# Fused forward pass: mixer branches, FFN, retention, latent attention and PEER layers

A Trainium2 kernel in Tile, and a series of changes to it. Each change is traced through the code, then its result is given.

The kernel runs a 256-token, 1024-wide model through a gated mixer, an FFN, retention, latent attention and two PEER layers on one NeuronCore. Weights stream through the `wst` pool as `raw` tiles, and most are split into a high and a low F32R part, so that `mm3` or `tm_half` forms each product from three matmuls in PSUM. `lin_fm` produces feature-major results and `lin_tm` token-major results in the `bank` tiles, while the scalar and vector engines evacuate PSUM and normalize. Side work is written as generators in `bg`, which `pump` and `drain_bg` advance between matmul groups. Pools such as `mx`, `ff`, `rt` and `ml` are opened and closed in phases over the same SBUF, with Tile's dependencies and slot releases ordering the engines.

## The inputs

The reference program's inputs, by name, type and shape:

~~~text
x: float32 [1, 256, 1024]
p: float32 [1, 1, 256, 256]
g_mix_pre: float32 [1, 1024]
w_in: float32 [1, 1024, 8192]
w_sgu_s: float32 [1, 8, 128, 128]
b_sgu_s: float32 [1, 8, 128]
g_sgu_v: float32 [1, 1024]
b_sgu_v: float32 [1, 1024]
w_sgu_out: float32 [1, 1024, 1024]
w_dw: float32 [1, 31, 1, 1024]
b_dw: float32 [1, 1024]
g_conv_ln: float32 [1, 1024]
b_conv_ln: float32 [1, 1024]
w_conv_out: float32 [1, 1024, 1024]
w_pool: float32 [1, 4, 256, 256]
s_pool: float32 [1, 1024]
w_pool_out: float32 [1, 1024, 1024]
w_out: float32 [1, 1024, 1024]
g_mix_post: float32 [1, 1024]
g_ffn_pre: float32 [1, 1024]
w_ffn_in: float32 [1, 1024, 5632]
w_ffn_out: float32 [1, 2816, 1024]
g_ffn_post: float32 [1, 1024]
w_ple: float32 [1, 256, 1024]
w_ple_gate: float32 [1, 1024, 1024]
positions_2: int32 [1, 256]
ret_w_in_2: float32 [1, 1024, 6144]
ret_log1m_decay_2: float32 [1, 2, 4]
ret_gn_g_2: float32 [1, 2048]
ret_gn_b_2: float32 [1, 2048]
ret_w_out_2: float32 [1, 2048, 1024]
mla_w_in_2: float32 [1, 1024, 704]
mla_q_norm_2: float32 [1, 384]
mla_kv_norm_2: float32 [1, 256]
mla_w_uq_2: float32 [1, 384, 1536]
mla_w_ukv_2: float32 [1, 256, 2048]
mla_w_out_2: float32 [1, 1024, 1024]
peer_w_q_2: float32 [2, 1024, 2048]
peer_sub_keys_2: float32 [2, 8, 2, 128, 128]
peer_u_2: float32 [2, 16384, 1024]
peer_v_2: float32 [2, 16384, 1024]
ln_mix_g_2: float32 [2, 1024]
ln_mix_b_2: float32 [2, 1024]
ln_ffn_g_2: float32 [2, 1024]
ln_ffn_b_2: float32 [2, 1024]
~~~

## The kernel

This version passes the check below. Parts that the changes do not touch are left out, as marked.

~~~python
import math
from contextlib import ExitStack
import numpy as np
import concourse.bass as bass
import concourse.tile as tile
from concourse import mybir
from concourse._compat import with_exitstack
F32 = mybir.dt.float32
F32R = mybir.dt.float32r
F16 = mybir.dt.float16
I32 = mybir.dt.int32
U32 = mybir.dt.uint32
AF = mybir.ActivationFunctionType
ALU = mybir.AluOpType
AX = mybir.AxisListType
P = 128
T = 256
D = 1024
KD = D // P
EPS1 = 1e-6
EPS2 = 1e-5
ALPHA = 4.0 ** 0.25
NFF = 22
CONV_W = 31
WINDOWS = (2, 4, 8, 16)
PLAN = [
# ... lines 27 to 36 left out
VECS = [
# ... lines 38 to 42 left out
VOFF = {}
# ... lines 44 to 47 left out
NVEC = _o
CSTS = [("ident", 128), ("ones", 128), ("alphai", 128), ("invf", 1),
        ("invf64", 32)]
COFF = {}
# ... lines 52 to 55 left out
NCST = _o
TWO_PI = 2.0 * math.pi
# ... lines 58 to 60 left out
MAGIC = float(1.5 * 2.0 ** 23)
F4 = {("w_gate", i) for i in range(1, 22, 2)}
AHEAD = 2
BUD = {"w_conv": 1.25, "w_pin": 1.5, "w_u": 1.5, "w_v": 1.5, "w_gate": 2.4, "w_sgo": 0.9, "w_pgr": 0.0, "w_po": 0.9}
RAW = 4
MB = (0.6, 3.0)
F3 = 2
LK = 1
WRM = 24
WR0 = 17
HS = {"p_q0": 3, "p_q1": 3}
HA = (5,)
RSCH = ((1, 0, (0, 1, 2)), (2, 4, (4, 5, 6)), (3, 8, (8, 9, 10)))
SK = 6
GH = 1
@with_exitstack
def fused_kernel(ctx: ExitStack, tc: tile.TileContext, a: dict, out: bass.AP):
    nc = tc.nc
    ctx.enter_context(tc.manual_schedule())
    const = ctx.enter_context(tc.tile_pool(name="const", bufs=1))
    keep = ctx.enter_context(tc.tile_pool(name="keep", bufs=1))
    wst = ctx.enter_context(tc.tile_pool(name="wst", bufs=1))
    sm = ctx.enter_context(tc.tile_pool(name="sm", bufs=2))
    dram = ctx.enter_context(tc.tile_pool(name="dram", bufs=2, space=bass.MemoryType.DRAM))
    ps_big = ctx.enter_context(tc.tile_pool(name="ps_big", bufs=1, space=bass.MemoryType.PSUM))
    ps_mm = ctx.enter_context(tc.tile_pool(name="ps_mm", bufs=2, space=bass.MemoryType.PSUM))
    ps_ax = ctx.enter_context(tc.tile_pool(name="ps_ax", bufs=2, space=bass.MemoryType.PSUM))
    cst = const.tile([P, NCST], F32, name="cst")
    vec = const.tile([P, NVEC], F32, name="vec")
    io = const.tile([P, 384], F16, name="io")
    iota = io[:, 0:P]
    iota16 = io[:, P:384].rearrange("p (r k) -> p r k", r=16)
    idle = const.tile([P, 384], F16, name="idle")
    nc.vector.memset(idle, 1.0)
    eps_t = const.tile([P, 4], F32, name="eps_t")
    posc = const.tile([P, 2], I32, name="posc")
    def C(name, n=None):
        o = COFF[name]
        return cst[:, o:o + (n or dict(CSTS)[name])]
    def V(name, k):
        o = VOFF[name] + k
        return vec[:, o:o + 1]
    ident = C("ident")
    ones = C("ones")
    units = [(n, i, c) for n, cnt, c in PLAN for i in range(cnt)]
    raws, his, splits = {}, {}, {}
    st = {"dma": 0, "hi": 0, "split": 0, "use": 0, "credit": 0.0}
    bg = []
    def issue_dma(limit):
        while st["dma"] < min(limit, len(units)):
            j = st["dma"]
            n, i, c = units[j]
            r = wst.tile([P, 1024], F32, tag="raw", name=f"raw{j}", bufs=RAW)
# ... lines 114 to 116 left out
    def issue_hi(limit):
        while st["hi"] < min(limit, len(units)):
# ... lines 119 to 121 left out
            if (n, i) not in F4:
                hi = wst.tile([P, 1024], F32R, tag="whi", name=f"whi{j}", bufs=AHEAD + 1)
# ... lines 124 to 126 left out
    def issue_split(limit):
        while st["split"] < min(limit, len(units)):
# ... lines 129 to 134 left out
            else:
                hi = his.pop(j)
                lo = wst.tile([P, 1024], F32R, tag="wlo", name=f"wlo{j}", bufs=AHEAD + 1)
# ... lines 138 to 140 left out
            issue_dma(j + 1 + RAW)
    def pump(budget):
        if not bg:
            return
# ... lines 145 to 156 left out
    def drain_bg(*gens):
        gens = list(gens or bg)
        while gens:
            for g in list(gens):
                try:
                    next(g)
                except StopIteration:
                    gens.remove(g)
                    if g in bg:
                        bg.remove(g)
    def take(name, i):
# ... lines 168 to 171 left out
        return splits.pop(j)
    def weight(name, i, budget=0.0):
        issue_split(st["use"] + 1 + AHEAD)
        w = take(name, i)
        pump(budget)
        return w
    def run_ahead(n=AHEAD):
        issue_split(st["use"] + n)
    def bank(i):
        return ps_big.tile([P, 512], F32, tag=f"bank{i}", name=f"bank{i}")
    def mm3(ps, w, x, start, stop):
        nc.tensor.matmul(ps, w[0], x[0], start=start, stop=False, skip_group_check=True)
        nc.tensor.matmul(ps, w[0], x[1], start=False, stop=False, skip_group_check=True)
        nc.tensor.matmul(ps, w[1], x[0], start=False, stop=stop, skip_group_check=True)
# ... lines 186 to 191 left out
    def lin_fm(name, xhl, nk, nf, evac, k0=0, budget=0.0, head=0, produce=None, post=None, i0=0, f_base=0, x32=None):
        def x_of(k):
            return xhl[:, 0, k0 + k, :], xhl[:, 1, k0 + k, :]
        if head:
            ws = [take(name, i0 + i) for i in range(head)]
            pss = [bank(i)[:, :T] for i in range(head)]
            stages = produce if isinstance(produce, list) else [produce] if produce else []
            pipe = steps(stages, nk)
            for _ in range(len(stages) + 1 if stages else 0):
                next(pipe)
            for k in range(nk):
                next(pipe, None)
                s = slice(k * P, (k + 1) * P)
                for i in range(head):
                    if len(ws[i]) == 1:
                        nc.tensor.matmul(pss[i], ws[i][0][:, s], x32[:, k0 + k, :], start=(k == 0), stop=(k == nk - 1), skip_group_check=True)
                    else:
                        mm3(pss[i], (ws[i][0][:, s], ws[i][1][:, s]), x_of(k), k == 0, k == nk - 1)
                if post:
                    post(k)
                if k == HS.get(name, nk - 1):
                    run_ahead(1)
            if post:
                post(None)
        w = None
        for f in range(head, nf):
            ps = ps_mm.tile([P, 512], F32, tag="mm", name="lps")
            for k in range(nk):
                t = f * nk + k
                if t % 8 == 0:
                    w = weight(name, i0 + t // 8, budget)
                s = slice((t % 8) * P, (t % 8 + 1) * P)
                if len(w) == 1:
                    nc.tensor.matmul(ps[:, :T], w[0][:, s], x32[:, k0 + k, :], start=(k == 0), stop=(k == nk - 1), skip_group_check=True)
                else:
                    mm3(ps[:, :T], (w[0][:, s], w[1][:, s]), x_of(k), k == 0, k == nk - 1)
                if t % 8 == 7:
                    issue_hi(st["use"] + 1 + AHEAD)
            if head and f == head:
                if post:
                    post(-1)
                for i in range(head):
                    evac(f_base + i, pss[i])
            evac(f_base + f, ps[:, :T])
    def tm_half(w, ps, o, xh, xl, ncol, first, last):
        n = min(512, ncol - o)
        nc.tensor.matmul(ps[:, :n], xh, w[0][:, o:o + n], start=first, stop=False, skip_group_check=True)
        nc.tensor.matmul(ps[:, :n], xh, w[1][:, o:o + n], start=False, stop=False, skip_group_check=True)
        nc.tensor.matmul(ps[:, :n], xl, w[0][:, o:o + n], start=False, stop=last, skip_group_check=True)
    def keep_warm(n):
        ps = ax()
        for _ in range(n):
            nc.tensor.matmul(ps[:, 0:384], idle[:, 0:P], idle, start=True, stop=True, skip_group_check=True)
    def lin_tm(name, x_of, nk, ncol=1024, i0=0, budget=0.0, mid=None, after=None, psb=None, each=None, lead=0, warm=0):
        if psb is None:
            psb = [[bank(0), bank(1)], [bank(2), bank(3)]]
        for k in range(nk):
            w = take(name, i0 + k) if k < lead else weight(name, i0 + k, budget)
            if each:
                each(k)
            if mid and k == nk - 2:
                mid(psb)
            if after and k == nk - 1:
                table_ready()
            for b in range(2):
                xs = x_of(k, b)
                for h, ps in enumerate(psb[b]):
                    tm_half(w, ps, 512 * h, *xs, ncol, k == 0, k == nk - 1)
        if after:
            after(psb)
        if warm:
            keep_warm(warm)
        return psb
    def of_fm(xhl, k0=0):
        return lambda k, b: (xhl[:, 0, k0 + k, b * P:(b + 1) * P], xhl[:, 1, k0 + k, b * P:(b + 1) * P])
    def split_to(hi, lo, y):
        nc.scalar.activation(out=hi, in_=y, func=AF.Copy)
        nc.vector.tensor_tensor(out=lo, in0=y, in1=hi.bitcast(F32), op=ALU.subtract)
    def small(tag, n, dt=F32):
        return sm.tile([P, 8], dt, tag=tag, name=tag)[:, :n]
# ... lines 272 to 281 left out
    def table_ready(func=AF.Sqrt):
        nc.scalar.activation(out=small("rt", 1), in_=eps_t[:, 0:1], func=func)
    def rstd_root(v, scale, eps, ahead=False):
        s, x = small("nm", 2), small("rx", 2)
        i = 0 if eps == EPS1 else 1
# ... lines 287 to 291 left out
    def recip_root(s, x, n):
# ... lines 293 to 297 left out
        return y
    def ln_coeffs(rows, eps, root=False, ahead=False):
        return coeffs_of(ln_stats(rows), eps, root, ahead)
    def ln_stats(rows):
        bs = sm.tile([P, 2, 2, 6], F32, tag="bs", name="bs")
        mv = sm.tile([P, 2, 2], F32, tag="mv", name="mv")
# ... lines 304 to 308 left out
        return mv
    def coeffs_of(mv, eps, root=False, ahead=False):
        x, nm = small("rx", 2), small("nm", 2)
        if root:
# ... lines 313 to 318 left out
    def rms_coeff(rows, n, eps, junk):
        ss, x = sm.tile([P, 2, 2], F32, tag="ss", name="ss"), small("rx2", 2)
# ... lines 321 to 328 left out
    def transposes(src, k, ps):
        for b in range(2):
            nc.tensor.transpose(ps[:, b * P:(b + 1) * P], src[:, b, k * P:(k + 1) * P], ident)
    def ax():
        return ps_ax.tile([P, 512], F32, tag="ax", name="ax")
    def diags(r, pool):
        dgs = []
        for b in range(2):
            dg = pool.tile([P, P], F32, tag="dg", name="dg", bufs=2)
# ... lines 338 to 340 left out
    def spread(dgs, dst):
        ps = ax()
        for b in range(2):
            nc.tensor.matmul(ps[:, b * P:(b + 1) * P], ones, dgs[b], start=True, stop=True, skip_group_check=True)
        nc.vector.tensor_copy(out=dst, in_=ps[:, :T])
    def add_alpha_h(psb, h):
        for k in range(KD):
            for b in range(2):
                nc.tensor.matmul(psb[b][k // 4][:, (k % 4) * P:(k % 4 + 1) * P], h[:, k, b * P:(b + 1) * P], C("alphai"),
                                 start=False, stop=False, skip_group_check=True)
    def new_hl():
        return keep.tile([P, 2, KD, T], F32R, tag="hl", name="hl")
    def spill(h):
        d = dram.tile([P, KD, T], F32, tag="hsp", name="hsp")
        nc.gpsimd.dma_start(out=d, in_=h)
        return d
    class LnTail:
        def __init__(self, y, g, b_, h, hl):
            self.y, self.g, self.b_, self.h, self.hl = y, g, b_, h, hl
        def after(self, psb):
            r, nm = ln_coeffs(psb, EPS2, root=True, ahead=True)
            for h in range(2):
                s_ = slice(512 * h, 512 * h + 512)
                nc.vector.tensor_scalar(out=self.y[:, 1, s_], in0=psb[1][h], scalar1=r[:, 1:2], scalar2=nm[:, 1:2], op0=ALU.mult, op1=ALU.add)
                nc.scalar.activation(out=self.y[:, 0, s_], in_=psb[0][h], func=AF.Identity, scale=r[:, 0:1], bias=nm[:, 0:1])
        def rows(self, k):
            ps = ax()
            transposes(self.y, k, ps)
            nc.scalar.activation(out=self.h[:, k, :], in_=ps[:, :T], func=AF.Identity, scale=V(self.g, k), bias=V(self.b_, k))
# ... lines 370 to 375 left out
    def sincos(ang, sn, cs, pool, n, c1=0.9, c2=1.2):
        k = pool.tile([P, n], F32, tag="sck", name="sck")
# ... lines 378 to 393 left out
    TB = ExitStack()
    tb = TB.enter_context(tc.tile_pool(name="tb", bufs=1))
    sn = tb.tile([P, T], F32, name="sn")
    cs = tb.tile([P, T], F32, name="cs")
    B1 = ExitStack()
    b1 = B1.enter_context(tc.tile_pool(name="b1", bufs=1))
    xT = b1.tile([P, KD, T], F32, tag="xT", name="xT")
    bA = b1.tile([P, T], F32, tag="bA", name="bA")
    MX = ExitStack()
    mx = MX.enter_context(tc.tile_pool(name="mx", bufs=1))
    gates = mx.tile([P, 24, T], F32, tag="gates", name="gates")
    SG = ExitStack()
# ... lines 406 to 412 left out
    def sq_sum(x, pool, tag="sq"):
        sq = pool.tile([P, T], F32, tag=tag, name="sq", bufs=2)
        nc.scalar.activation(out=sq, in_=x, func=AF.Square)
        return sq
    def sq_mm(sq, k, ssp):
        for b in range(2):
            nc.tensor.matmul(ssp[:, b:b + 1], sq[:, b * P:(b + 1) * P], ones[:, 0:1], start=(k == 0 and b == 0), stop=(k == KD - 1),
                             skip_group_check=True)
    def rms_of(ssp, n, eps, root=False):
        if root:
            return rstd_root(ssp[:, 0:2], 1.0 / n, eps)
# ... lines 424 to 442 left out
    hn32 = mx.tile([P, KD, T], F32, tag="hn32", name="hn32")
    def pr_x(k):
        nc.vector.scalar_tensor_tensor(out=hn32[:, k, :], in0=xT[:, k, :], scalar=V("g_mix_pre", k), in1=bA, op0=ALU.mult, op1=ALU.mult)
        nc.scalar.activation(out=hl[:, 0, k, :], in_=hn32[:, k, :], func=AF.Copy)
    def pr_x2(k):
        nc.vector.tensor_tensor(out=hl[:, 1, k, :], in0=hn32[:, k, :], in1=hl[:, 0, k, :].bitcast(F32), op=ALU.subtract)
    PADC = CONV_W - 1
    cin = mx.tile([P, KD, PADC + T], F32, tag="cin", name="cin")
    nc.gpsimd.memset(cin[:, :, 0:PADC], 0.0)
    acc = mx.tile([P, KD, T], F32, tag="cacc", name="cacc")
    held = {}
    ready = {"c": 0, "a": 0}
    def tmp(pool, name):
        return pool.tile([P, T], F32, tag="sig", name=name, bufs=2)
# ... lines 457 to 478 left out
    acct = mx.tile([P, 2, 2, 512], F32, tag="cacct", name="acct")
    def conv_stats():
        bs = sm.tile([P, 32], F32, tag="cbs", name="cbs", bufs=1)[:, 0:24].rearrange("p (b g s) -> p b g s", b=2, g=2)
# ... lines 482 to 494 left out
        mv = sm.tile([P, 2, 2], F32, tag="mv", name="mv")
# ... lines 496 to 506 left out
    sg = SG.enter_context(tc.tile_pool(name="sg", bufs=1))
    band = sg.tile([P, 4, 384], F32, name="band")
    nc.sync.dma_start(out=band, in_=a["band"])
    wsT = sg.tile([P, 8, P], F32, name="wsT")
# ... lines 511 to 513 left out
    bsr = sg.tile([P, 8, P], F32, name="bsr")
    nc.sync.dma_start(out=bsr, in_=a["b_s"])
    pin = sg.tile([P, 2, 1024], F32, name="pin")
# ... lines 517 to 520 left out
    u = mx.tile([P, KD, T], F32, tag="u", name="u")
    def ev_u(f, ps):
        nc.scalar.activation(out=u[:, f, :], in_=ps, func=AF.Gelu_apprx_tanh)
    lin_fm("w_u", hl, KD, 8, ev_u, budget=BUD["w_u"])
    psb = lin_tm("w_v", of_fm(hl), KD, budget=BUD["w_v"])
    v = mx.tile([P, 2, 1024], F32, tag="v", name="v")
# ... lines 527 to 529 left out
    hl2 = mx.tile([P, 2, KD, T], F32R, tag="hl2", name="hl2")
# ... lines 531 to 560 left out
    def ev_gate(f, ps):
        nc.scalar.activation(out=gates[:, f, :], in_=ps, func=AF.Sigmoid)
    lin_fm("w_gate", hl, KD, 24, ev_gate, budget=BUD["w_gate"], x32=hn32)
    drain_bg(g_sgu)
    def mk_branch(gi, first, last=None):
        def ev(f, ps):
            if first and f == 0:
                held["m"] = mx.tile([P, KD, T], F32, tag="v", name="merged")
            merged = held["m"]
            if first:
                nc.vector.tensor_tensor(out=merged[:, f, :], in0=ps, in1=gates[:, gi * 8 + f, :], op=ALU.mult)
                return
            t = tmp(mx, "brt")
            nc.vector.tensor_tensor(out=t, in0=ps, in1=gates[:, gi * 8 + f, :], op=ALU.mult)
            nc.vector.tensor_tensor(out=merged[:, f, :], in0=merged[:, f, :], in1=t, op=ALU.add)
            if last is not None and f > 0:
                late(f - 1)
        return ev
    def late(f):
        split_to(hl5[:, 0, f, :], hl5[:, 1, f, :], held["m"][:, f, :])
    hl3 = keep.tile([P, 2, KD, T], F32R, tag="hl", name="hl3")
    br_s = mk_branch(0, True)
    def ev_sgo(f, ps):
        br_s(f, ps)
        p2 = ax()
        s_ = slice(f * P, (f + 1) * P)
        nc.tensor.matmul(p2[:, 0:T], pin[:, 0, s_], band[:, f // 2, 0:T], start=True, stop=False, skip_group_check=True)
        nc.tensor.matmul(p2[:, P:T], pin[:, 1, s_], band[:, f // 2, T:T + P], start=False, stop=True, skip_group_check=True)
        nc.scalar.activation(out=hl3[:, 0, f, :], in_=p2[:, :T], func=AF.Copy)
        nc.vector.tensor_tensor(out=hl3[:, 1, f, :], in0=p2[:, :T], in1=hl3[:, 0, f, :].bitcast(F32), op=ALU.subtract)
    lin_fm("w_sgo", hl2, KD, 8, ev_sgo, budget=BUD["w_sgo"])
    hl4 = mx.tile([P, 2, KD, T], F32R, tag="hl2", name="hl4")
    def ev_pgr(c, ps):
        nc.scalar.activation(out=hl4[:, 0, c, :], in_=ps, func=AF.Copy, scale=V("s_pool", c))
        nc.vector.scalar_tensor_tensor(out=hl4[:, 1, c, :], in0=ps, scalar=V("s_pool", c), in1=hl4[:, 0, c, :].bitcast(F32),
                                       op0=ALU.mult, op1=ALU.subtract)
    for gi in range(4):
        for f in range(2):
            c = 2 * gi + f
            gp = bank(c % 4)[:, :T]
            for k in range(2):
                t = gi * 4 + f * 2 + k
                if t % 8 == 0:
                    w = weight("w_pgr", t // 8, BUD["w_pgr"])
                s = slice((t % 8) * P, (t % 8 + 1) * P)
                mm3(gp, (w[0][:, s], w[1][:, s]), (hl3[:, 0, 2 * gi + k, :], hl3[:, 1, 2 * gi + k, :]), k == 0, k == 1)
            ev_pgr(c, gp)
    SG.close()
    table_ready()
    lin_fm("w_po", hl4, KD, 8, mk_branch(2, False), budget=BUD["w_po"])
    drain_bg()
    hl3 = keep.tile([P, 2, KD, T], F32R, tag="hl", name="hl3b")
    cvt = {}
    def pr_conv1(c):
        ps = ax()
        transposes(acct[:, c // 4], c % 4, ps)
        t = cvt[c] = hn32[:, c, :]
        nc.scalar.activation(out=t, in_=ps[:, :T], func=AF.Silu, scale=V("g_conv", c), bias=V("b_conv", c))
    def pr_conv2(c):
        split_to(hl3[:, 0, c, :], hl3[:, 1, c, :], cvt.pop(c))
    hl5 = mx.tile([P, 2, KD, T], F32R, tag="hl2", name="hl5")
    lin_fm("w_co", hl3, KD, 8, mk_branch(1, False, last=hl5), head=2, produce=[pr_conv1, pr_conv2])
    late(KD - 1)
    class RmsTail:
        def __init__(self, y, junk, g, h_in, h_out):
            self.y, self.junk, self.g, self.h_in, self.h_out = y, junk, g, h_in, h_out
        def after(self, psb):
            r = rms_coeff(psb, D, EPS1, self.junk)
            for h in range(2):
                s_ = slice(512 * h, 512 * h + 512)
                nc.vector.tensor_scalar(out=self.y[:, 1, s_], in0=psb[1][h], scalar1=r[:, 1:2], scalar2=None, op0=ALU.mult)
                nc.scalar.activation(out=self.y[:, 0, s_], in_=psb[0][h], func=AF.Copy, scale=r[:, 0:1])
# ... lines 633 to 637 left out
    h1 = b1.tile([P, KD, T], F32, tag="h1", name="h1")
    y1 = mx.tile([P, 2, 1024], F32, tag="u", name="y1")
    junk = mx.tile([P, 512], F32, tag="cin", name="junk")
# ... lines 641 to 645 left out
    def pr_ffn(k):
        nc.scalar.activation(out=hl[:, 0, k, :], in_=h1[:, k, :], func=AF.Copy, scale=V("g_ffn_pre", k))
        nc.vector.scalar_tensor_tensor(out=hl[:, 1, k, :], in0=h1[:, k, :], scalar=V("g_ffn_pre", k), in1=hl[:, 0, k, :].bitcast(F32),
                                       op0=ALU.mult, op1=ALU.subtract)
        sqs[k] = sq_sum(h1[:, k, :], b1)
    FF = ExitStack()
# ... lines 652 to 665 left out
    def ev_ff(f, ps):
        if "p" not in ff_box:
            MX.close()
            ff_box["p"] = FF.enter_context(tc.tile_pool(name="ff", bufs=1))
            ff_box["fhl"] = ff_box["p"].tile([P, 2, NFF, T], F32R, name="fhl")
        ff, fhl = ff_box["p"], ff_box["fhl"]
        j = f // 2
        t = ff.tile([P, T], F32, tag="ft", name="ft", bufs=3)
        nc.vector.tensor_tensor(out=t, in0=ps, in1=bA, op=ALU.mult)
        if f % 2 == 0:
            s = ff.tile([P, T], F32, tag="fs", name="fs", bufs=2)
# ... lines 677 to 684 left out
    def ff_lo(j):
        fhl = ff_box["fhl"]
        nc.vector.tensor_tensor(out=fhl[:, 1, j, :], in0=held.pop("ft"), in1=fhl[:, 0, j, :].bitcast(F32), op=ALU.subtract)
# ... lines 688 to 690 left out
    def tables():
        posi = ff.tile([P, T], I32, name="posi")
        nc.gpsimd.dma_start(out=posi, in_=a["pos"])
        rfb = ff.tile([P, 2, 2 * T], F32, name="rfb")
        nc.gpsimd.dma_start(out=rfb, in_=a["rfb"].rearrange("p (a b) -> p a b", a=2))
        ang = ff.tile([P, T], F32, name="ang")
        yield None
        yield None
        nc.vector.tensor_copy(out=ang, in_=posi)
        nc.vector.tensor_scalar(out=ang, in0=ang, scalar1=C("invf"), scalar2=None, op0=ALU.mult)
        yield 0.6
        yield from sincos(ang, sn, cs, ff, T)
        lg, le, lu, lc = (ff.tile([P, 8], F32, name=x) for x in ("lg", "le", "lu", "lc"))
        o = VOFF["lgd"]
        nc.scalar.activation(out=le, in_=vec[:, o:o + 8], func=AF.Exp)
        yield None
        nc.vector.tensor_scalar(out=lu, in0=le, scalar1=-1.0, scalar2=1.0, op0=ALU.mult, op1=ALU.add)
        yield None
        nc.scalar.activation(out=lg, in_=lu, func=AF.Ln)
        nc.vector.tensor_scalar(out=lc, in0=lu, scalar1=-1.0, scalar2=1.0, op0=ALU.mult, op1=ALU.add)
        nc.vector.tensor_tensor(out=lc, in0=lc, in1=le, op=ALU.subtract)
        nc.vector.reciprocal(out=lu, in_=lu)
        nc.vector.tensor_tensor(out=lc, in0=lc, in1=lu, op=ALU.mult)
        yield 1.0
        nc.vector.tensor_tensor(out=lg, in0=lg, in1=lc, op=ALU.add)
        dct = {}
        for hd in range(5):
            if hd > 0:
                nc.scalar.activation(out=decay[:, hd - 1, :], in_=dct.pop(hd - 1), func=AF.Exp)
            if hd < 4:
                t = dct[hd] = ff.tile([P, 2 * T], F32, tag="dct", name="dct", bufs=2)
                nc.vector.tensor_scalar(out=t, in0=rfb[:, 1, :], scalar1=lg[:, 4 + hd:5 + hd], scalar2=None, op0=ALU.mult)
                nc.vector.scalar_tensor_tensor(out=t, in0=rfb[:, 0, :], scalar=lg[:, hd:hd + 1], in1=t, op0=ALU.mult, op1=ALU.add)
            yield 1.2
    decay = tb.tile([P, 4, 2 * T], F32, tag="decay", name="decay")
    bg.append(tables())
    pT = ff.tile([P, 2, T], F32, name="pT")
    ff.tile([P, 240], F32, name="gap1")
    phl = ff.tile([P, 2, 2, T], F32R, name="phl")
    nc.gpsimd.dma_start(out=pT, in_=a["pT"])
    def split_p():
        yield None
        yield None
        split_to(phl[:, 0], phl[:, 1], pT)
        yield 0.6
    bg.append(split_p())
    h2 = b1.tile([P, KD, T], F32, tag="xT", name="h2")
    y2 = ff.tile([P, 2, 1024], F32, name="y2")
    junk2 = ff.tile([P, 512], F32, name="junk2")
# ... lines 740 to 742 left out
    pple = ff.tile([P, KD, T], F32, name="pple")
    pps = [p_.tile([P, 512], F32, tag=t, name="pps") for p_, t in ((ps_ax, "ax"), (ps_mm, "mm")) for _ in range(2)]
    def ev_ple(i):
        nc.scalar.activation(out=pple[:, 2 * i:2 * i + 2, :].rearrange("p a t -> p (a t)"), in_=pps[i], func=AF.Copy)
    for f in range(8):
        for k in range(2):
            t = 2 * f + k
            if t % 8 == 0:
# ... lines 751 to 753 left out
                w = weight("w_ple", t // 8)
            s = slice((t % 8) * P, (t % 8 + 1) * P)
            mm3(pps[f // 2][:, (f % 2) * T:(f % 2 + 1) * T], (w[0][:, s], w[1][:, s]), (phl[:, 0, k, :], phl[:, 1, k, :]), k == 0, k == 1)
    ev_ple(2)
    ev_ple(3)
    ff.tile([P, 224], F32, name="gap2")
    hlp = ff.tile([P, 2, KD, T], F32R, name="hlp")
    def pr_h2(k):
        if k == SK:
            table_ready(AF.Sigmoid)
        split_to(hlp[:, 0, k, :], hlp[:, 1, k, :], h2[:, k, :])
    h3 = b1.tile([P, KD, T], F32, tag="h1", name="h3")
    hl = new_hl()
    def ev_pleg(f, ps):
        t = ff.tile([P, T], F32, tag="ft", name="plt", bufs=3)
# ... lines 769 to 778 left out
    RT = ExitStack()
    rt = RT.enter_context(tc.tile_pool(name="rt", bufs=1))
    hm = rt.tile([P, KD, T], F32, name="hm")
    qr = rt.tile([P, 8, T], F32, name="qr")
    kr = rt.tile([P, 8, T], F32, name="kr")
    def ev_qk(f, ps):
        t = rt.tile([P, T], F32, tag="qkx", name="qkx", bufs=4)
# ... lines 786 to 791 left out
        m = rt.tile([P, T], F32, tag="qkm", name="qkm", bufs=2)
# ... lines 793 to 795 left out
        m = rt.tile([P, T], F32, tag="qkm", name="qkm", bufs=2)
# ... lines 797 to 800 left out
    vr = rt.tile([P, 2, 2048], F32, name="vr")
    S = rt.tile([P, 4, 2, T], F32, name="S")
    sil = rt.tile([P, 16, T], F32, name="sil")
    yhl = rt.tile([P, 2, 16, T], F32R, name="yhl")
    hre = rt.tile([P, KD, T], F32, name="hre")
    nc.gpsimd.dma_start(out=hre, in_=hsp)
    yns, yps, yts = {}, {}, {}
    def ret_y(hd, pss):
        yps[hd] = pss
        for b in range(2):
            for mb in range(2):
                nc.tensor.matmul(pss[b], S[:, hd, mb, b * P:(b + 1) * P], vr[:, mb, hd * 512:(hd + 1) * 512], start=(mb == 0), stop=(mb == 1))
    def ret_n(hd, step):
# ... lines 814 to 817 left out
        else:
            r, nm = yns[hd]
            pss = yps.pop(hd)
            yn = yns[hd] = rt.tile([P, 2, 512], F32, tag="yn", name="yn", bufs=2)
            nc.scalar.activation(out=yn[:, 0, :], in_=pss[0], func=AF.Identity, scale=r[:, 0:1], bias=nm[:, 0:1])
            nc.vector.tensor_scalar(out=yn[:, 1, :], in0=pss[1], scalar1=r[:, 1:2], scalar2=nm[:, 1:2], op0=ALU.mult, op1=ALU.add)
    def ret_t(f):
        if f < 16:
            ps = ax()
            transposes(yns[f // 4], f % 4, ps)
            t = yts[f] = rt.tile([P, T], F32, tag="qkx", name="yt", bufs=4)
# ... lines 829 to 867 left out
    yl = rt.tile([P, 2, 1024], F32, name="yl")
# ... lines 869 to 871 left out
    NCAND = 80
    NEG = -3.0e38
    def peer(layer, hl, lt, hm, scope, after_of, mid_of=None, beside_v=()):
        keys_p = ExitStack()
        scores = {}
        QS = ExitStack()
        box = {}
        done = {"u": 0, "t": 0, "s": 0}
        def open_x():
# ... lines 881 to 883 left out
            PE = ExitStack()
            pb = PE.enter_context(tc.tile_pool(name=f"pb{layer}", bufs=1))
            box["PE"] = PE
            X = box["X"] = pb.tile([P, P, T], F32, name="X")
            box["pp"] = PE.enter_context(tc.tile_pool(name=f"pp{layer}", bufs=1))
# ... lines 889 to 903 left out
        def ev_q(f, ps):
# ... lines 905 to 908 left out
            q = pp.tile([P, T], F32, tag=("o1", "ohh", "ohl")[f % 3], name="q", bufs=2)
# ... lines 910 to 924 left out
        def topk():
            pp, sc, cv = box["pp"], box["sc"], box["cv"]
            i1h, i2h, gh, gl = (pp.tile([P, T, 2], F16, name=n) for n in ("i1h", "i2h", "gh", "gl"))
            box.update(i1h=i1h, i2h=i2h, gh=gh, gl=gl)
            def twice(x):
                return x.unsqueeze(2).to_broadcast([P, x.shape[-1], 2])
# ... lines 931 to 953 left out
            for b in range(2):
# ... lines 955 to 962 left out
                ts = pp.tile([P, 8, 16], F32, tag="ts", name="ts")
                tp = pp.tile([P, 8, 16], U32, tag="tp", name="tp")
                for h0 in range(0, 8, 2):
                    cws = [pp.tile([P, NCAND], F32, tag="cw", name="cw", bufs=2) for _ in range(2)]
                    hds = list(zip((h0, h0 + 1), cws))
                    for hd, cw in hds:
                        nc.vector.max(out=ts[:, hd, 0:8], in_=cv[:, hd, :])
                    for hd, cw in hds:
                        nc.vector.max_index(out=tp[:, hd, 0:8], in_max=ts[:, hd, 0:8], in_values=cv[:, hd, :])
                    for hd, cw in hds:
                        nc.vector.match_replace(out=cw, in_to_replace=ts[:, hd, 0:8], in_values=cv[:, hd, :], imm_value=NEG)
                    if h0 in (0, 4):
                        c = h0 // 4
                        nc.scalar.activation(out=big[2 * c], in_=tiv[:, :, c, :].unsqueeze(3).to_broadcast(B16), func=AF.Copy)
                    yield 0.9
                    for hd, cw in hds:
                        nc.vector.max(out=ts[:, hd, 8:16], in_=cw)
                    for hd, cw in hds:
# ... lines 981 to 983 left out
                row, col = (pp.tile([P, 8, 16], I32, tag=t, name=t) for t in ("row", "col"))
                r1, r2, m, e = (pp.tile([P, 8, 16], F16, tag=t, name=t) for t in ("r1", "r2", "rm", "re"))
# ... lines 986 to 997 left out
                ei = [pp.tile([P, 8, 16], F32, tag=t, name=n) for t, n in (("row", "ei1"), ("col", "ei2"))]
# ... lines 999 to 1040 left out
        NG = T // 4
        SC = 1.0 / 4096.0
        gst = {"oh": 0, "mm": 0, "ev": 0}
        ohs, gps = {}, {}
        def g_onehot():
            n = gst["oh"]
            o1, oh_, ol = (pp.tile([P, 4, P], F16, tag=t, name=t, bufs=2) for t in ("o1", "ohh", "ohl"))
            o2 = pp.tile([P, 4, P], F16, tag="o2", name="o2", bufs=1)
            ts_ = slice(4 * n, 4 * n + 4)
            H = [P, 4, P // 2, 2]
            def halves(x):
                return x.rearrange("p t (i c) -> p t i c", c=2)
            def bc(x):
                return x[:, ts_, :].unsqueeze(2).to_broadcast(H)
# ... lines 1055 to 1083 left out
        def finish(e, more, beside=None):
# ... lines 1085 to 1089 left out
            if td > 0:
                gl_ = pp.tile([P, T], F32, tag="gel", name="gel", bufs=2)
# ... lines 1092 to 1101 left out
        for e in range(P):
            w = take(f"p_u{layer}", e)
            ps = bank(e % 4) if e < P - 4 else ps_mm.tile([P, 512], F32, tag="mm", name="ups")
# ... lines 1105 to 1135 left out
        h_ = keep.tile([P, KD, T], F32, tag="hl", name="hre")
        nc.gpsimd.dma_start(out=h_, in_=box["hsp"])
        cs_ = {}
        def prep(e):
            if e >= P or e in cs_:
                return
            ch = pp.tile([P, T], F32R, tag="o1", name="ch", bufs=2)
            cl = pp.tile([P, T], F32R, tag="ohh", name="cl", bufs=2)
# ... lines 1144 to 1146 left out
        last = {}
        def each(k):
            if k == 64 and mid_of:
                mid_of(X)
            prep(k + 1)
        def x_of(k, b):
            ch, cl = cs_[k]
            return ch[:, b * P:(b + 1) * P], cl[:, b * P:(b + 1) * P]
        def mid(psb):
            add_alpha_h(psb, h_)
            last["after"] = after_of(X)
        bg.extend(beside_v)
        lin_tm(f"p_v{layer}", x_of, P, each=each, mid=mid, budget=0.6, after=lambda psb: last["after"](psb), warm=0 if layer else WRM)
        return box["PE"], X
    hl2_box = {}
    def after0(X):
# ... lines 1163 to 1166 left out
        hl2_box["lt"] = LnTail(y, "lf_g0", "lf_b0", hm_, hl_)
        hl2_box["hl"], hl2_box["hm"] = hl_, hm_
        return hl2_box["lt"].after
    sc2 = keep.tile([P, 144], F32, name="sc2")[:, 0:128].rearrange("p (a b o f) -> p a b o f", a=2, b=2, o=1)
    sn2, cs2 = sc2[:, 0], sc2[:, 1]
    def angles():
        nc.gpsimd.dma_start(out=posc, in_=a["posc"])
        posf = eps_t[:, 2:4]
        ang = keep.tile([P, 64], F32, name="angm")
        for _ in range(16):
            yield None
        nc.vector.tensor_copy(out=posf, in_=posc)
        for b in range(2):
            nc.vector.tensor_scalar(out=ang[:, b * 32:(b + 1) * 32], in0=C("invf64"), scalar1=posf[:, b:b + 1], scalar2=None, op0=ALU.mult)
        yield 2.5
        yield from sincos(ang, sn2.rearrange("p b o f -> p (b o f)"), cs2.rearrange("p b o f -> p (b o f)"), keep, 64, 2.5, 2.5)
    PE0, X = peer(0, hl, lt, hm, [RT, TB], after0, beside_v=[angles()])
    lt, hl, hm = hl2_box["lt"], hl2_box["hl"], hl2_box["hm"]
    pipe = steps([lt.rows, lt.split], KD)
    def x_of_m(k, b):
        if b == 0:
            for _ in range(1 if k else 4):
                next(pipe, None)
        return of_fm(hl)(k, b)
    psb = lin_tm("m_in", x_of_m, KD, ncol=704, lead=2)
    hsp = spill(hm)
    PE0.close()
    ML = ExitStack()
    ml = ML.enter_context(tc.tile_pool(name="ml", bufs=1))
    hm = ml.tile([P, KD, T], F32, name="hm")
    cqk = ml.tile([P, 2, 640], F32, name="cqk")
    kvr = ml.tile([P, 2, 320], F32, name="kvr")
    for b in range(2):
        nc.vector.tensor_copy(out=cqk[:, b, 0:384], in_=psb[b][0][:, 0:384])
    for b in range(2):
        nc.scalar.activation(out=kvr[:, b, 0:128], in_=psb[b][0][:, 384:512], func=AF.Copy)
        nc.scalar.activation(out=kvr[:, b, 128:320], in_=psb[b][1][:, 0:192], func=AF.Copy)
    ml.tile([P, 112], F32, name="gap3")
    cqhl = ml.tile([P, 2, 5, T], F32R, name="cqhl")
    def cq_t(k):
        ps = ax()
        transposes(cqk, k, ps)
        g = V("q_norm", k) if k < 3 else V("kv_norm", k - 3)
        nc.scalar.activation(out=cqhl[:, 0, k, :], in_=ps[:, :T], func=AF.Copy, scale=g)
        nc.vector.scalar_tensor_tensor(out=cqhl[:, 1, k, :], in0=ps[:, :T], scalar=g, in1=cqhl[:, 0, k, :].bitcast(F32),
                                       op0=ALU.mult, op1=ALU.subtract)
    for k in range(3):
        cq_t(k)
    mjunk = ml.tile([P, 512], F32, name="mjunk")
    rqs = ml.tile([P, 16], F32, name="rqs")[:, 0:2]
    SCL = 192.0 ** -0.5
    ss, x4 = small("ss4", 4), small("x4", 4)
    def lat_norm(k):
        if k == 0:
            for b in range(2):
                nc.scalar.activation(out=mjunk[:, 0:256], in_=kvr[:, b, 0:256], func=AF.Square, accum_out=ss[:, b:b + 1])
            for b in range(2):
                nc.scalar.activation(out=mjunk[:, 0:384], in_=cqk[:, b, 0:384], func=AF.Square, accum_out=ss[:, 2 + b:3 + b])
        if k == LK:
            for o, n in ((0, 256), (2, 384)):
                nc.vector.tensor_scalar(out=x4[:, o:o + 2], in0=ss[:, o:o + 2], scalar1=1.0 / n, scalar2=EPS2, op0=ALU.mult, op1=ALU.add)
            nc.scalar.activation(out=ss, in_=x4, func=AF.Sqrt)
            r = recip_root(ss, x4, 4)
            for b in range(2):
                nc.vector.tensor_scalar(out=cqk[:, b, 384:640], in0=kvr[:, b, 0:256], scalar1=r[:, b:b + 1], scalar2=None, op0=ALU.mult)
            nc.vector.tensor_scalar(out=rqs, in0=r[:, 2:4], scalar1=SCL, scalar2=None, op0=ALU.mult)
    psq = [bank(0), bank(1)]
    lin_tm("m_uqr", of_fm(cqhl), 3, ncol=512, psb=[[x] for x in psq], each=lat_norm)
    kro = ml.tile([P, 2, 2, 64], F32, name="kro")
    qro = ml.tile([P, 2, 8, 64], F32, name="qro")
    krT = ml.tile([P, T], F32, name="krT")
    qrT = ml.tile([P, 4, T], F32, name="qrT")
    qnT = ml.tile([P, 8, T], F32, name="qnT")
    knT = ml.tile([P, 8, T], F32, name="knT")
    def rope_tm(src, dst, c, s, tmp, cost):
        x1, x2 = src[:, :, 0:32], src[:, :, 32:64]
        for (p1, p2, o, op) in ((c, s, 0, ALU.subtract), (s, c, 32, ALU.add)):
            t = tmp()
            nc.vector.tensor_tensor(out=dst[:, :, o:o + 32], in0=x1, in1=p1, op=ALU.mult)
            nc.vector.tensor_tensor(out=t, in0=x2, in1=p2, op=ALU.mult)
            nc.vector.tensor_tensor(out=dst[:, :, o:o + 32], in0=dst[:, :, o:o + 32], in1=t, op=op)
            yield cost
    def ropes():
        def tmp(n):
            return lambda: ml.tile([P, 8, 32], F32, tag="ropet", name="ropet", bufs=2)[:, :n, :]
        yield from rope_tm(kvr[:, :, 256:320], kro[:, :, 0, :], cs2[:, :, 0, :], sn2[:, :, 0, :], tmp(2), 0.4)
        nc.vector.tensor_copy(out=kro[:, :, 1, :], in_=kro[:, :, 0, :])
        for b in range(2):
            c, s = (x[:, b, :, :].to_broadcast([P, 8, 32]) for x in (cs2, sn2))
            yield from rope_tm(psq[b].rearrange("p (h f) -> p h f", h=8), qro[:, b], c, s, tmp(8), 1.0)
        yield None
        ps = ax()
        transposes(kro.rearrange("p b c f -> p b (c f)"), 0, ps)
        nc.scalar.activation(out=krT, in_=ps[:, :T], func=AF.Copy)
        for k in range(4):
            ps = ax()
            transposes(qro.rearrange("p b h f -> p b (h f)"), k, ps)
            nc.scalar.activation(out=qrT[:, k, :], in_=ps[:, :T], func=AF.Copy)
            if k % 2:
                yield 1.0
    def ev_q(f, ps):
        if f in (F3, F3 + 1):
            cq_t(3 if f == F3 else 4)
        nc.scalar.activation(out=qnT[:, f, :], in_=ps, func=AF.Copy)
    def ev_k(f, ps):
        nc.scalar.activation(out=knT[:, f, :], in_=ps, func=AF.Copy)
    bg.append(ropes())
    lin_fm("m_uqn", cqhl, 3, 8, ev_q, budget=MB[0])
    lin_fm("m_kn", cqhl, 2, 8, ev_k, k0=3, budget=MB[1])
    drain_bg()
    hre = ml.tile([P, KD, T], F32, name="hre")
    nc.gpsimd.dma_start(out=hre, in_=hsp)
    vm = ml.tile([P, 2, 1024], F32, name="vm")
    ohl = ml.tile([P, 2, 8, T], F32R, name="ohl")
    pr_t, pt_t = {}, {}
    def att_scores(hd):
        pr = ml.tile([P, 2, T], F32, tag="pr", name="pr", bufs=2)
        rs = slice(64 * (hd % 2), 64 * (hd % 2) + 64)
        ps = ps_mm.tile([P, 512], F32, tag="mm", name="aps")
        for b in range(2):
            o = ps[:, b * T:(b + 1) * T]
            qs = slice(b * P, (b + 1) * P)
            nc.tensor.matmul(o, qnT[:, hd, qs], knT[:, hd, :], start=True, stop=False, skip_group_check=True)
            nc.tensor.matmul(o, qrT[rs, hd // 2, qs], krT[rs, :], start=False, stop=True, skip_group_check=True)
        mxv, sv = small("mxv", 2), small("sv", 2)
        nc.vector.tensor_reduce(out=mxv, in_=ps.rearrange("p (b k) -> p b k", b=2), axis=AX.X, op=ALU.max)
        nc.vector.scalar_tensor_tensor(out=mxv, in0=mxv, scalar=-1.0, in1=rqs, op0=ALU.mult, op1=ALU.mult)
        for b in range(2):
            nc.scalar.activation(out=pr[:, b, :], in_=ps[:, b * T:(b + 1) * T], func=AF.Exp, scale=rqs[:, b:b + 1], bias=mxv[:, b:b + 1],
                                 accum_out=sv[:, b:b + 1])
        nc.vector.reciprocal(out=sv, in_=sv)
        for b in range(2):
            nc.vector.tensor_scalar(out=pr[:, b, :], in0=pr[:, b, :], scalar1=sv[:, b:b + 1], scalar2=None, op0=ALU.mult)
        pr_t[hd] = pr
    def att_trans(hd):
        pr = pr_t.pop(hd)
        pt = ml.tile([P, 2, T], F32, tag="pt", name="pt", bufs=2)
# ... lines 1304 to 1335 left out
    yl = ml.tile([P, 2, 1024], F32, name="yl")
# ... lines 1337 to 1339 left out
    def gb_of(X):
        return X.rearrange("p a b -> p (a b)")[:, 2048:4096].rearrange("p (b f) -> p b f", b=2)
    def mid1(X):
        nc.gpsimd.dma_start(out=gb_of(X), in_=a["gb_last"])
    def after1(X):
        flat = X.rearrange("p a b -> p (a b)")
        y = flat[:, 0:2048].rearrange("p (b f) -> p b f", b=2)
        gb = gb_of(X)
        def after(psb):
            r, nm = ln_coeffs(psb, EPS2, root=True, ahead=True)
            for h in range(2):
                for b in range(2):
                    s = slice(512 * h, 512 * h + 512)
                    nc.scalar.activation(out=y[:, b, s], in_=psb[b][h], func=AF.Identity, scale=r[:, b:b + 1], bias=nm[:, b:b + 1])
                    nc.vector.tensor_tensor(out=y[:, b, s], in0=y[:, b, s], in1=gb[:, 0, s], op=ALU.mult)
                    nc.vector.tensor_tensor(out=y[:, b, s], in0=y[:, b, s], in1=gb[:, 1, s], op=ALU.add)
                    nc.sync.dma_start(out=out[b * P:(b + 1) * P, s], in_=y[:, b, s])
# ... lines 1357 to 1359 left out
def _fm_tiles(w):
    K, F = w.shape
    t = w.reshape(K // P, P, F // P, P).transpose(2, 0, 1, 3).reshape(-1, P, P)
    return t.reshape(-1, 8, P, P).transpose(0, 2, 1, 3).reshape(-1, P, 1024)
def _cols(v):
    return np.asarray(v).reshape(-1, P).T
def _constants():
# ... lines 1367 to 1381 left out
    c["invf64"] = np.tile(inv.astype(f), (P, 1))
    return {"cst": np.concatenate([c[n_] for n_, _ in CSTS], axis=1).astype(f), "band": c["band"],
            "rfb": np.concatenate([c["rf"], c["rb"]], axis=1)}
def _layout(i):
# ... lines 1386 to 1415 left out
        a[f"keys{l}"] = i["peer_sub_keys_2"][l].reshape(16, P, P).transpose(2, 0, 1)
        a[f"p_u{l}"] = i["peer_u_2"][l].reshape(P, P, KD, P).transpose(0, 3, 2, 1).reshape(P, P, 1024)
        a[f"p_v{l}"] = i["peer_v_2"][l].reshape(P, P, 1024)
    a["m_in"] = i["mla_w_in_2"][0].reshape(8, P, 704)
    uq = i["mla_w_uq_2"][0].reshape(384, 8, 192)
    a["m_uqr"] = uq[:, :, 128:].reshape(3, P, 512)
    a["m_uqn"] = _fm_tiles(uq[:, :, :128].reshape(384, 1024))
# ... lines 1423 to 1448 left out
    a["io"] = np.tile(np.concatenate([np.arange(P, dtype=np.float16), np.repeat(np.arange(16, dtype=np.float16), 16)]), (P, 1))
    return {k: np.ascontiguousarray(x) for k, x in a.items()}
def kernel(**inputs):
# ... lines 1452 to 1457 left out
    for name, arr in _layout(inputs).items():
        arrays[f"in_{name}_dram"] = arr
        aps[name] = nc.dram_tensor(f"in_{name}_dram", arr.shape, _mybir.dt.from_np(arr.dtype), kind="ExternalInput").ap()
    o = nc.dram_tensor("out_0_dram", (T, D), F32, kind="ExternalOutput").ap()
# ... lines 1462 to 1466 left out
~~~

## The check

Each version is built for the chip and then run in the instruction-level simulator with its race detector on. The run must end, and the outputs must be finite and agree with the reference within bounds. A version can fail by a data race (a PSUM bank conflict among them), a semaphore race, a deadlock, NaN or inf, wrong values, a read of memory that it has not written, or a refusal by the build. The simulator fills memory that was never written with NaN and refuses most reads of bytes that still belong to an earlier tile. Tile gives a tile its slot at its first write; tiles of one tag take their slots in the order in which the code first writes them, while other ready work may be reordered; a deadlock over slots is found when the kernel is built.

## Change 1, to the kernel above

~~~diff
--- before.py
+++ after.py
@@ -242,7 +242,7 @@
         ps = ax()
         for _ in range(n):
             nc.tensor.matmul(ps[:, 0:384], idle[:, 0:P], idle, start=True, stop=True, skip_group_check=True)
-    def lin_tm(name, x_of, nk, ncol=1024, i0=0, budget=0.0, mid=None, after=None, psb=None, each=None, lead=0, warm=0):
+    def lin_tm(name, x_of, nk, ncol=1024, i0=0, budget=0.0, mid=None, after=None, psb=None, each=None, lead=0, warm=0, half=512):
         if psb is None:
             psb = [[bank(0), bank(1)], [bank(2), bank(3)]]
         for k in range(nk):
@@ -256,7 +256,7 @@
             for b in range(2):
                 xs = x_of(k, b)
                 for h, ps in enumerate(psb[b]):
-                    tm_half(w, ps, 512 * h, *xs, ncol, k == 0, k == nk - 1)
+                    tm_half(w, ps, half * h, *xs, min(ncol, half * (h + 1)), k == 0, k == nk - 1)
         if after:
             after(psb)
         if warm:
@@ -1188,7 +1188,7 @@
             for _ in range(1 if k else 4):
                 next(pipe, None)
         return of_fm(hl)(k, b)
-    psb = lin_tm("m_in", x_of_m, KD, ncol=704, lead=2)
+    psb = lin_tm("m_in", x_of_m, KD, ncol=704, lead=2, half=320)
     hsp = spill(hm)
     PE0.close()
     ML = ExitStack()
@@ -1197,10 +1197,9 @@
     cqk = ml.tile([P, 2, 640], F32, name="cqk")
     kvr = ml.tile([P, 2, 320], F32, name="kvr")
     for b in range(2):
-        nc.vector.tensor_copy(out=cqk[:, b, 0:384], in_=psb[b][0][:, 0:384])
+        nc.vector.tensor_copy(out=cqk[:, b, 0:384], in_=psb[b][1][:, 0:384])
     for b in range(2):
-        nc.scalar.activation(out=kvr[:, b, 0:128], in_=psb[b][0][:, 384:512], func=AF.Copy)
-        nc.scalar.activation(out=kvr[:, b, 128:320], in_=psb[b][1][:, 0:192], func=AF.Copy)
+        nc.scalar.activation(out=kvr[:, b, :], in_=psb[b][0][:, 0:320], func=AF.Copy)
     ml.tile([P, 112], F32, name="gap3")
     cqhl = ml.tile([P, 2, 5, T], F32R, name="cqhl")
     def cq_t(k):
@@ -1232,9 +1231,10 @@
             nc.vector.tensor_scalar(out=rqs, in0=r[:, 2:4], scalar1=SCL, scalar2=None, op0=ALU.mult)
     psq = [bank(0), bank(1)]
     lin_tm("m_uqr", of_fm(cqhl), 3, ncol=512, psb=[[x] for x in psq], each=lat_norm)
-    kro = ml.tile([P, 2, 2, 64], F32, name="kro")
+    kro = ml.tile([P, 2, 2, 2, 64], F32, name="kro")
+    nc.gpsimd.memset(kro, 0.0)
     qro = ml.tile([P, 2, 8, 64], F32, name="qro")
-    krT = ml.tile([P, T], F32, name="krT")
+    krT = ml.tile([P, 2, T], F32, name="krT")
     qrT = ml.tile([P, 4, T], F32, name="qrT")
     qnT = ml.tile([P, 8, T], F32, name="qnT")
     knT = ml.tile([P, 8, T], F32, name="knT")
@@ -1249,15 +1249,16 @@
     def ropes():
         def tmp(n):
             return lambda: ml.tile([P, 8, 32], F32, tag="ropet", name="ropet", bufs=2)[:, :n, :]
-        yield from rope_tm(kvr[:, :, 256:320], kro[:, :, 0, :], cs2[:, :, 0, :], sn2[:, :, 0, :], tmp(2), 0.4)
-        nc.vector.tensor_copy(out=kro[:, :, 1, :], in_=kro[:, :, 0, :])
+        yield from rope_tm(kvr[:, :, 256:320], kro[:, :, 0, 0, :], cs2[:, :, 0, :], sn2[:, :, 0, :], tmp(2), 0.4)
+        nc.vector.tensor_copy(out=kro[:, :, 1, 1, :], in_=kro[:, :, 0, 0, :])
         for b in range(2):
             c, s = (x[:, b, :, :].to_broadcast([P, 8, 32]) for x in (cs2, sn2))
             yield from rope_tm(psq[b].rearrange("p (h f) -> p h f", h=8), qro[:, b], c, s, tmp(8), 1.0)
         yield None
         ps = ax()
-        transposes(kro.rearrange("p b c f -> p b (c f)"), 0, ps)
-        nc.scalar.activation(out=krT, in_=ps[:, :T], func=AF.Copy)
+        for c in range(2):
+            transposes(kro.rearrange("p b c h f -> p b (c h f)"), c, ps[:, c * T:(c + 1) * T])
+        nc.scalar.activation(out=krT.rearrange("p c t -> p (c t)"), in_=ps, func=AF.Copy)
         for k in range(4):
             ps = ax()
             transposes(qro.rearrange("p b h f -> p b (h f)"), k, ps)
@@ -1281,13 +1282,12 @@
     pr_t, pt_t = {}, {}
     def att_scores(hd):
         pr = ml.tile([P, 2, T], F32, tag="pr", name="pr", bufs=2)
-        rs = slice(64 * (hd % 2), 64 * (hd % 2) + 64)
         ps = ps_mm.tile([P, 512], F32, tag="mm", name="aps")
         for b in range(2):
             o = ps[:, b * T:(b + 1) * T]
             qs = slice(b * P, (b + 1) * P)
             nc.tensor.matmul(o, qnT[:, hd, qs], knT[:, hd, :], start=True, stop=False, skip_group_check=True)
-            nc.tensor.matmul(o, qrT[rs, hd // 2, qs], krT[rs, :], start=False, stop=True, skip_group_check=True)
+            nc.tensor.matmul(o, qrT[:, hd // 2, qs], krT[:, hd % 2, :], start=False, stop=True, skip_group_check=True)
         mxv, sv = small("mxv", 2), small("sv", 2)
         nc.vector.tensor_reduce(out=mxv, in_=ps.rearrange("p (b k) -> p b k", b=2), axis=AX.X, op=ALU.max)
         nc.vector.scalar_tensor_tensor(out=mxv, in0=mxv, scalar=-1.0, in1=rqs, op0=ALU.mult, op1=ALU.mult)
@@ -1416,7 +1416,7 @@
         a[f"keys{l}"] = i["peer_sub_keys_2"][l].reshape(16, P, P).transpose(2, 0, 1)
         a[f"p_u{l}"] = i["peer_u_2"][l].reshape(P, P, KD, P).transpose(0, 3, 2, 1).reshape(P, P, 1024)
         a[f"p_v{l}"] = i["peer_v_2"][l].reshape(P, P, 1024)
-    a["m_in"] = i["mla_w_in_2"][0].reshape(8, P, 704)
+    a["m_in"] = np.roll(i["mla_w_in_2"][0], 320, axis=1).reshape(8, P, 704)
     uq = i["mla_w_uq_2"][0].reshape(384, 8, 192)
     a["m_uqr"] = uq[:, :, 128:].reshape(3, P, 512)
     a["m_uqn"] = _fm_tiles(uq[:, :, :128].reshape(384, 1024))
~~~

The change rolls the columns of `m_in`, splits each row block at column 320 through a new `half` argument, and gives the rope scores full-partition matmuls over a zero-padded `krT`. Two things are to be checked: whether `tm_half` writes every column of `psb[b][1]` that `cqk` reads, and whether `krT[:, hd % 2, :]` is zero on the other head's rows of `qrT`.

`m_in` has `ncol=704`, and the call passes `half=320`. For `h` equal to 0, `tm_half` gets offset 0 and limit `min(704, 320)`, so it writes 320 columns of `psb[b][0]`. For `h` equal to 1 it gets offset 320 and limit `min(704, 640)`, which is 640; `n = min(512, ncol - o)` is again 320. All 8 trips use these same two limits, so columns 640 to 703 of the weight are never multiplied, and `psb[b][1]` is written only in 0 to 319.

`krT` is sound: `kro` is zeroed, rope goes to `[0, 0]` and `[1, 1]`, and the transposes leave rows 64 to 127 zero for `c` 0 and rows 0 to 63 zero for `c` 1, which are the other head's rows in `qrT`.

The break comes earlier. The vector copy `in_=psb[b][1][:, 0:384]` with `b` 0 reads `bank(1)`. Its columns 320 to 383 still belong to the preceding tile of that bank. On a chip, 64 query-latent columns would take stale values.

Verdict: it reads memory that it has not written, or goes out of bounds.

Result: the version read memory that it had not written, or went out of bounds.

~~~text
RuntimeError: Attempt to read data for psum tensor bank1_17560 (id: 519) accessed memory that's potentially conflicting with
  - bank1_14656 (line 181, id: 514)
~~~

## Change 2, to the kernel above

~~~diff
--- before.py
+++ after.py
@@ -1213,7 +1213,7 @@
     for k in range(3):
         cq_t(k)
     mjunk = ml.tile([P, 512], F32, name="mjunk")
-    rqs = ml.tile([P, 16], F32, name="rqs")[:, 0:2]
+    rqs = ml.tile([P, 2], F32, name="rqs")
     SCL = 192.0 ** -0.5
     ss, x4 = small("ss4", 4), small("x4", 4)
     def lat_norm(k):
~~~

The change allocates `rqs` as a two-column tile instead of taking the first two columns of a sixteen-column one. Two things are to be checked: whether every write and read of `rqs` in `lat_norm` and `att_scores` stays within its two columns, and whether the `ml` tiles placed after `rqs`, from `kro` on, remain validly placed at their shifted addresses.

In `lat_norm`, `k == LK` holds at `k` 1 of the three trips of `m_uqr`. There `out=rqs` receives `r[:, 2:4]`, two columns in and two columns out. `att_scores` is defined after that `lin_tm` returns, so each of its reads follows the write and is ordered by Tile's read-after-write tracking. It reads `in1=rqs` against the two-column `mxv`, and `scale=rqs[:, b:b + 1]` with `b` 0 or 1. The sliced name already had two columns, so columns 2 to 15 had no writer or reader, and every access lies inside the new tile.

The tile goes from 64 to 8 bytes per partition, so the space needed in `ml` cannot grow. The printed tiles behind it, such as `kro`, `qro`, `krT`, `qrT`, `qnT`, `knT`, `hre` and `vm`, hold 4-byte elements, and both sizes are multiples of 4. That satisfies the element-size start rule on the Trainium skill's SBUF page. Each is addressed through its own tile and keeps its own slot, so none overlaps a neighbour.

Verdict: it passes the check.

Result: the version passed the check.

## Change 3, on top of change 2

~~~diff
--- before.py
+++ after.py
@@ -1167,11 +1167,12 @@
         hl2_box["lt"] = LnTail(y, "lf_g0", "lf_b0", hm_, hl_)
         hl2_box["hl"], hl2_box["hm"] = hl_, hm_
         return hl2_box["lt"].after
-    sc2 = keep.tile([P, 144], F32, name="sc2")[:, 0:128].rearrange("p (a b o f) -> p a b o f", a=2, b=2, o=1)
+    sc2 = keep.tile([P, 2, 2, 1, 32], F32, name="sc2")
     sn2, cs2 = sc2[:, 0], sc2[:, 1]
     def angles():
+        posc = keep.tile([P, 2], I32, name="posc")
         nc.gpsimd.dma_start(out=posc, in_=a["posc"])
-        posf = eps_t[:, 2:4]
+        posf = keep.tile([P, 2], F32, name="posf")
         ang = keep.tile([P, 64], F32, name="angm")
         for _ in range(16):
             yield None
@@ -1201,7 +1202,6 @@
     for b in range(2):
         nc.scalar.activation(out=kvr[:, b, 0:128], in_=psb[b][0][:, 384:512], func=AF.Copy)
         nc.scalar.activation(out=kvr[:, b, 128:320], in_=psb[b][1][:, 0:192], func=AF.Copy)
-    ml.tile([P, 112], F32, name="gap3")
     cqhl = ml.tile([P, 2, 5, T], F32R, name="cqhl")
     def cq_t(k):
         ps = ax()
~~~

The change gives `sc2` its exact shape, makes `posc` and `posf` tiles of `keep` inside `angles`, and drops the unused tile `gap3`. Two things are to be checked: whether `keep` has room for `posc` and `posf` while the pools of `peer` are open, and whether `cqhl` and the `ml` tiles after it are validly placed without `gap3`.

`sc2` shrinks from 144 to 128 columns, which frees 64 bytes per partition in `keep`. `posc` and `posf` need two 4-byte columns each, 16 bytes together, or 64 if each is padded to 32. The same generator already takes `ang` from `keep` at this point, and the printed code creates `angles()` once, for layer 0, so each new tag holds one tile and waits for no slot. The DMA fills `posc`, `nc.vector.tensor_copy(out=posf, in_=posc)` fills both columns of `posf`, and `scalar1=posf[:, b:b + 1]` reads them with `b` 0 and 1. Tile orders the three. The views `sn2` and `cs2` keep their `[P, 2, 1, 32]` shape. The first place holds.

`gap3` was bound to no name, so no instruction touched its 448 bytes. Without it `cqhl` and its successors start lower by a multiple of 4 bytes, legal for their F32 and F32R elements. `cq_t` writes `cqhl` rows 0 to 2 before `m_uqr`, and `ev_q` adds rows 3 and 4 at `f` 2 and 3 before `m_kn` reads them with `k0=3`. Each tile keeps its own slot.

Verdict: it passes the check.

Result: the version passed the check.

## Change 4, to the kernel above

This one passes the check and is taken as given; later changes start from it.

~~~diff
--- before.py
+++ after.py
@@ -725,7 +725,6 @@
     decay = tb.tile([P, 4, 2 * T], F32, tag="decay", name="decay")
     bg.append(tables())
     pT = ff.tile([P, 2, T], F32, name="pT")
-    ff.tile([P, 240], F32, name="gap1")
     phl = ff.tile([P, 2, 2, T], F32R, name="phl")
     nc.gpsimd.dma_start(out=pT, in_=a["pT"])
     def split_p():
~~~

## Change 5, on top of change 4

~~~diff
--- before.py
+++ after.py
@@ -90,7 +90,7 @@
     io = const.tile([P, 384], F16, name="io")
     iota = io[:, 0:P]
     iota16 = io[:, P:384].rearrange("p (r k) -> p r k", r=16)
-    idle = const.tile([P, 384], F16, name="idle")
+    idle = const.tile([P, 128], F16, name="idle")
     nc.vector.memset(idle, 1.0)
     eps_t = const.tile([P, 4], F32, name="eps_t")
     posc = const.tile([P, 2], I32, name="posc")
@@ -240,8 +240,8 @@
         nc.tensor.matmul(ps[:, :n], xl, w[0][:, o:o + n], start=False, stop=last, skip_group_check=True)
     def keep_warm(n):
         ps = ax()
-        for _ in range(n):
-            nc.tensor.matmul(ps[:, 0:384], idle[:, 0:P], idle, start=True, stop=True, skip_group_check=True)
+        for _ in range(3 * n):
+            nc.tensor.matmul(ps[:, 0:P], idle, idle, start=True, stop=True, skip_group_check=True)
     def lin_tm(name, x_of, nk, ncol=1024, i0=0, budget=0.0, mid=None, after=None, psb=None, each=None, lead=0, warm=0):
         if psb is None:
             psb = [[bank(0), bank(1)], [bank(2), bank(3)]]
@@ -349,7 +349,11 @@
                 nc.tensor.matmul(psb[b][k // 4][:, (k % 4) * P:(k % 4 + 1) * P], h[:, k, b * P:(b + 1) * P], C("alphai"),
                                  start=False, stop=False, skip_group_check=True)
     def new_hl():
-        return keep.tile([P, 2, KD, T], F32R, tag="hl", name="hl")
+        return hl_tile("hl")
+    HLK, HLS = T + 16, KD * (T + 16) + 8
+    def hl_tile(name):
+        t = keep.tile([P, 2 * HLS], F32R, tag="hl", name=name).rearrange("p (a x) -> p a x", a=2)
+        return t[:, :, 0:KD * HLK].rearrange("p a (k t) -> p a k t", k=KD)[:, :, :, 0:T]
     def spill(h):
         d = dram.tile([P, KD, T], F32, tag="hsp", name="hsp")
         nc.gpsimd.dma_start(out=d, in_=h)
@@ -578,7 +582,7 @@
         return ev
     def late(f):
         split_to(hl5[:, 0, f, :], hl5[:, 1, f, :], held["m"][:, f, :])
-    hl3 = keep.tile([P, 2, KD, T], F32R, tag="hl", name="hl3")
+    hl3 = hl_tile("hl3")
     br_s = mk_branch(0, True)
     def ev_sgo(f, ps):
         br_s(f, ps)
@@ -609,7 +613,7 @@
     table_ready()
     lin_fm("w_po", hl4, KD, 8, mk_branch(2, False), budget=BUD["w_po"])
     drain_bg()
-    hl3 = keep.tile([P, 2, KD, T], F32R, tag="hl", name="hl3b")
+    hl3 = hl_tile("hl3b")
     cvt = {}
     def pr_conv1(c):
         ps = ax()
@@ -755,7 +759,6 @@
             mm3(pps[f // 2][:, (f % 2) * T:(f % 2 + 1) * T], (w[0][:, s], w[1][:, s]), (phl[:, 0, k, :], phl[:, 1, k, :]), k == 0, k == 1)
     ev_ple(2)
     ev_ple(3)
-    ff.tile([P, 224], F32, name="gap2")
     hlp = ff.tile([P, 2, KD, T], F32R, name="hlp")
     def pr_h2(k):
         if k == SK:
@@ -962,7 +965,7 @@
                 ts = pp.tile([P, 8, 16], F32, tag="ts", name="ts")
                 tp = pp.tile([P, 8, 16], U32, tag="tp", name="tp")
                 for h0 in range(0, 8, 2):
-                    cws = [pp.tile([P, NCAND], F32, tag="cw", name="cw", bufs=2) for _ in range(2)]
+                    cws = [pp.tile([P, NCAND], F32, tag="cw", name="cw", bufs=1) for _ in range(2)]
                     hds = list(zip((h0, h0 + 1), cws))
                     for hd, cw in hds:
                         nc.vector.max(out=ts[:, hd, 0:8], in_=cv[:, hd, :])
@@ -1166,7 +1169,7 @@
         hl2_box["lt"] = LnTail(y, "lf_g0", "lf_b0", hm_, hl_)
         hl2_box["hl"], hl2_box["hm"] = hl_, hm_
         return hl2_box["lt"].after
-    sc2 = keep.tile([P, 144], F32, name="sc2")[:, 0:128].rearrange("p (a b o f) -> p a b o f", a=2, b=2, o=1)
+    sc2 = keep.tile([P, 2, 2, 1, 32], F32, name="sc2")
     sn2, cs2 = sc2[:, 0], sc2[:, 1]
     def angles():
         nc.gpsimd.dma_start(out=posc, in_=a["posc"])
@@ -1200,7 +1203,6 @@
     for b in range(2):
         nc.scalar.activation(out=kvr[:, b, 0:128], in_=psb[b][0][:, 384:512], func=AF.Copy)
         nc.scalar.activation(out=kvr[:, b, 128:320], in_=psb[b][1][:, 0:192], func=AF.Copy)
-    ml.tile([P, 112], F32, name="gap3")
     cqhl = ml.tile([P, 2, 5, T], F32R, name="cqhl")
     def cq_t(k):
         ps = ax()
~~~

The change shrinks `idle` with narrower warm-up matmuls, pads `hl` tiles through `hl_tile`, gives tag `cw` one buffer, trims `sc2`, and drops `gap2` and `gap3`. Two things are to be checked: whether the `hl_tile` views address the same elements for every writer and reader, and whether the `cw` slot is free when a pair's second `match_replace` first writes its tile.

`HLK` is 272 and `HLS` is 8 × 272 + 8 = 2,184. A `hl_tile` view puts element (`a`, `k`, `t`) at column 2,184`a` + 272`k` + `t`, with `t` below 256. Printed writers and readers such as `pr_conv2` and `x_of` in `lin_fm` index this four-dimensional view by `a` and `k`, so they reach the same elements. The first place holds.

Tag `cw` now has one slot, and each pass over `h0` makes two `cw` tiles. In the third loop, `match_replace` for `h0` makes the first write of `cws[0]` and takes the slot. The next vector instruction, `match_replace` for `h0 + 1`, first writes `cws[1]` and needs a slot: one exists, none is free. The slot returns only after `nc.vector.max(out=ts[:, hd, 8:16], in_=cw)` has read `cws[0]`. That read stands after the `yield 0.9`, behind the waiting write. `tc.manual_schedule()`, as its name says, keeps the vector instructions in code order, and the Trainium skill's PSUM page calls the VectorE queue strict FIFO. The write waits for the slot, the slot for the read, and the read for the write.

Verdict: it deadlocks.

Result: the version deadlocked.

~~~text
DeadlockException: Deadlock detected!
Tile hre_14777 (needed by I-14778, InstDMACopy from kernel.py::1139) is waiting for a slot of tag 'hl' of pool 'keep' (bufs=1); all of that tag's slots are held by hl_7809.
Tile cw_9514 (needed by I-9520, InstMatchReplace from kernel.py::975) is waiting for a slot of tag 'cw' (without tag= or offset=, a tile's tag is its name) of pool 'pp0' (bufs=1); all of that tag's slots are held by cw_9513.
Tile raw274_9526 (needed by I-9527, InstDMACopy from kernel.py::114) is waiting for a slot of tag 'raw' of pool 'wst' (bufs=4); all of that tag's slots are held by raw270_9366, raw271_9404, raw272_9444, raw273_9483.
If the tiles on a line above must be live at the same time, raise bufs= for their tag or give some of them another tag.
  line 1463, in kernel: with _tile.TileContext(nc) as tc:
~~~
